# A change to a kernel

A Trainium2 kernel in Tile. Each change is traced through the code before it is run; then its result is given, and at the end why.

## The inputs

From the reference program:

~~~python
D_MODEL = 1024
BATCH = 1
SEQ = 512
DEPTH = 1
A_HEADS = 8
A_KV_HEADS = 2
A_HEAD_DIM = 64
WINDOW = 128
BLOCK = 128
B_HEADS = 8
B_NOPE_DIM = 64
B_ROPE_DIM = 32
B_V_DIM = 64
B_Q_RANK = 768
B_KV_RANK = 256
ROPE_THETA = 10000.0
N_GROUPS = 4
EXPERTS_PER_GROUP = 8
N_EXPERTS = N_GROUPS * EXPERTS_PER_GROUP
EXPERT_FF = 256
TOP_K_IN_GROUP = 2
LN_EPS = 1e-5
RMS_EPS = 1e-6
DEEPNORM_ALPHA = (2 * DEPTH) ** 0.25
DEEPNORM_BETA = (8 * DEPTH) ** -0.25
A_Q_COLS = A_HEADS * A_HEAD_DIM
A_KV_COLS = A_KV_HEADS * A_HEAD_DIM
A_WIDTH = A_HEADS * A_HEAD_DIM
B_WIDTH = B_HEADS * B_V_DIM
MIX_WIDTH = A_WIDTH + B_WIDTH
IN_SPLITS = (A_Q_COLS,
             A_Q_COLS + A_KV_COLS,
             A_Q_COLS + 2 * A_KV_COLS,
             A_Q_COLS + 2 * A_KV_COLS + B_Q_RANK,
             A_Q_COLS + 2 * A_KV_COLS + B_Q_RANK + B_KV_RANK)
IN_COLS = A_Q_COLS + 2 * A_KV_COLS + B_Q_RANK + B_KV_RANK + B_ROPE_DIM
NEG_BIG = -1e30
_drawn_inputs = setup_inputs
def setup_inputs(seed: int = 0) -> dict:
    key = jax.random.key(seed)
    ks = jax.random.split(key, 26)
    L, D = DEPTH, D_MODEL
    f32 = jnp.float32
    def nrm(k, shape, scale):
        return jax.random.normal(k, shape, f32) * scale
    offs = jax.random.randint(ks[1], (BATCH, 1), 0, 4096, dtype=jnp.int32)
    positions = jnp.arange(SEQ, dtype=jnp.int32)[None, :] + offs
    return {
        "x": nrm(ks[0], (BATCH, SEQ, D), 1.0),
        "positions": positions,
        "ln_emb_g": 1.0 + nrm(ks[2], (D,), 0.02),
        "ln_emb_b": nrm(ks[3], (D,), 0.02),
        "w_in": nrm(ks[4], (L, D, IN_COLS), D ** -0.5),
        "a_sink": nrm(ks[5], (L, A_HEADS), 1.0),
        "q_a_norm_g": 1.0 + nrm(ks[6], (L, B_Q_RANK), 0.02),
        "w_q_b": nrm(ks[7], (L, B_Q_RANK, B_HEADS * (B_NOPE_DIM + B_ROPE_DIM)), B_Q_RANK ** -0.5),
        "kv_a_norm_g": 1.0 + nrm(ks[8], (L, B_KV_RANK), 0.02),
        "w_kv_b": nrm(ks[9], (L, B_KV_RANK, B_HEADS * (B_NOPE_DIM + B_V_DIM)), B_KV_RANK ** -0.5),
        "out_norm_a_g": 1.0 + nrm(ks[10], (L, A_WIDTH), 0.02),
        "out_norm_b_g": 1.0 + nrm(ks[11], (L, B_WIDTH), 0.02),
        "w_out": nrm(ks[12], (L, MIX_WIDTH, D), MIX_WIDTH ** -0.5 * DEEPNORM_BETA),
        "ln_attn_g": 1.0 + nrm(ks[13], (L, D), 0.02),
        "ln_attn_b": nrm(ks[14], (L, D), 0.02),
        "w_group": nrm(ks[15], (L, D, N_GROUPS), D ** -0.5),
        "b_group": nrm(ks[16], (L, N_GROUPS), 0.01),
        "w_expert": nrm(ks[17], (L, D, N_EXPERTS), D ** -0.5),
        "b_expert": nrm(ks[18], (L, N_EXPERTS), 0.01),
        "w_gate": nrm(ks[19], (L, N_EXPERTS, D, EXPERT_FF), D ** -0.5),
        "w_up": nrm(ks[20], (L, N_EXPERTS, D, EXPERT_FF), D ** -0.5),
        "w_down": nrm(ks[21], (L, N_EXPERTS, EXPERT_FF, D), EXPERT_FF ** -0.5 * DEEPNORM_BETA),
        "ln_ffn_g": 1.0 + nrm(ks[22], (L, D), 0.02),
        "ln_ffn_b": nrm(ks[23], (L, D), 0.02),
    }
def setup_inputs(seed=0):
    import zlib
    import numpy as np
    out = dict(_drawn_inputs(seed))
    spreads = {}
    factors = {'a_sink': 8.0,
     'q_a_norm_g': 5.322,
     'kv_a_norm_g': 4.053,
     'out_norm_a_g': 42.89,
     'out_norm_b_g': 45.474,
     'b_group': 27.894,
     'b_expert': 8.0,
     'ln_ffn_g': 22.529,
     'ln_ffn_b': 23.212}
    for name, (base, spread) in spreads.items():
        noise = np.random.default_rng([zlib.crc32(name.encode()), seed]).standard_normal(out[name].shape)
        drawn = base * np.exp(spread * noise) if base else spread * noise
        out[name] = __import__('jax').numpy.asarray(drawn.astype(out[name].dtype))
    for name, factor in factors.items():
        out[name] = (out[name] * factor).astype(out[name].dtype)
    return out
~~~

## The kernel

This version passes the check below. Parts that the changes do not touch are left out, as marked.

~~~python
from collections import deque
from contextlib import ExitStack
import numpy as np
import concourse.bass as bass
import concourse.bacc as bacc
import concourse.tile as tile
from concourse.bass import ds
from concourse import mybir
from concourse.bass_utils import run_bass_kernel_spmd
F32 = mybir.dt.float32
F32R = mybir.dt.float32r
BF16 = mybir.dt.bfloat16
I32 = mybir.dt.int32
AF = mybir.ActivationFunctionType
ALU = mybir.AluOpType
AX = mybir.AxisListType
P = 128
S = 512
D = 1024
NT = S // P
NK = D // P
H = 8
NE = 32
FF = 256
CAP = 64
NCOMB = 2
LN_EPS = 1e-5
RMS_EPS = 1e-6
ALPHA = 2.0 ** 0.25
BIG = 1e30
C_ID = 0
C_IOTA = C_ID + 128
C_TOK = C_IOTA + CAP
C_DESC = C_TOK + NT
C_CAPS = C_DESC + NE
C_KEEP = C_CAPS + 7
C_MASK = C_KEEP
C_TRI = C_MASK + 384
C_INVA = C_TRI + 128
C_INVB = C_INVA + 32
C_N = C_INVB + 16
# ... lines 42 to 57 left out
def f32v(ap):
    return ap.bitcast(F32)
def build(tc, A, out, dbg=None):
    nc = tc.nc
    V, SC, PO, PE, SY = nc.vector, nc.scalar, nc.gpsimd, nc.tensor, nc.sync
    top = ExitStack()
    def pool(stack, name, bufs=1, side="left", space=None):
        if space is None:
            return stack.enter_context(tc.tile_pool(name=name, bufs=bufs, side=side, reuse_waits="tile"))
        return stack.enter_context(tc.tile_pool(name=name, bufs=bufs, space=space, reuse_waits="tile"))
    def dump(name, ap):
        if dbg is not None and name in dbg:
            SY.dma_start(out=dbg[name], in_=ap)
    yd = nc.dram_tensor("moe_rows", (2 * S, D), F32, kind="Internal").ap()
    side = deque()
    def tick(width=1):
        for g in list(side)[:width]:
            try:
                next(g)
            except StopIteration:
                side.remove(g)
    with top:
# ... lines 80 to 82 left out
        z = [hp.tile([P, D], F32, name=f"z{t}") for t in range(NT)]
        Mb = [hp.tile([P, NE], BF16, name=f"Mb{t}") for t in range(NT)]
        cnti = hp.tile([P, NE // 2 + 1], I32, name="cnti")
        cmb = [hp.tile([P, NE, 3], F32R, name=f"cmb{t}") for t in range(NT)]
        posm = [hp.tile([P, NE], F32, name=f"posm{t}") for t in range(NT)]
        m1 = pool(top, "m1")
        qall = m1.tile([P, NT, H, P], F32R, name="qall", tag="gu2")
        kall = m1.tile([P, 2, 2, S], F32R, name="kall", tag="dn2")
        vas = ExitStack()
        vap = pool(vas, "va")
        va0 = vap.tile([P, NT, P], F32, name="va0")
# ... lines 94 to 100 left out
        cst = cp.tile([P, C_KEEP], F32, name="cst")
        xs = []
        def load_x(t):
            x_ = lp.tile([P, D], F32, name="xt", bufs=3)
            for i in range(2):
                SY.dma_start(out=x_[:, 512 * i:512 * i + 512], in_=A["x"][0, t * P:(t + 1) * P, 512 * i:512 * i + 512])
            xs.append(x_)
        def bvec(pl, src, n, name):
            t = pl.tile([P, n], F32, name=name)
            SY.dma_start(out=t, in_=src.partition_broadcast(P))
            return t
# ... lines 112 to 114 left out
        SY.dma_start(out=cst, in_=A["cst"][:, :C_KEEP])
        def chunk_load(pieces):
            n = sum(w for _, w in pieces)
            hs = []
            for kk in range(2):
                wf = wp.tile([P, 4, 512], F32, name="wf", bufs=2)
# ... lines 121 to 126 left out
                wh = wp.tile([P, 4, 512], F32R, name="wh", bufs=2)
                wl = wp.tile([P, 4, 512], F32R, name="wl", bufs=2)
# ... lines 129 to 136 left out
        mhalf = cp.tile([P, 4], F32, name="mhalf")
        V.memset(mhalf, -0.5)
        def rsqrt(dst, src, mul, eps, post=None):
            n = dst.shape[-1]
            t = small.tile([P, n], F32, name="rsq_t")
            V.tensor_scalar(t, src, mul, eps, ALU.mult, ALU.add)
            if post is None:
                PO.tensor_tensor(dst, t, mhalf[:, :n], ALU.pow)
            else:
                t2 = small.tile([P, n], F32, name="rsq_t2")
                PO.tensor_tensor(t2, t, mhalf[:, :n], ALU.pow)
                V.tensor_scalar(dst, t2, post, None, ALU.mult)
        def ln_stats(src):
            st = small.tile([P, 2, 6], F32, name="ln_st")
            for i in range(2):
                V.bn_stats(st[:, i, :], src[:, 512 * i:512 * i + 512])
            mv = small.tile([P, 2], F32, name="ln_mv")
            V.bn_aggr(mv, st.rearrange("p a b -> p (a b)"))
            rs = small.tile([P, 1], F32, name="ln_rs")
            rsqrt(rs, mv[:, 1:2], 1.0, LN_EPS)
            return mv, rs
        def layer_norm(src, dst, g, b, tmp, parts=1):
            mv, rs = ln_stats(src)
            w = D // parts
            for i in range(parts):
                sl = slice(w * i, w * i + w)
                V.scalar_tensor_tensor(tmp[:, sl], src[:, sl], mv[:, 0:1], g[:, sl], ALU.subtract, ALU.mult)
                V.scalar_tensor_tensor(dst[:, sl], tmp[:, sl], rs, b[:, sl], ALU.mult, ALU.add)
        def split(src, hi, lo, ev=None):
            SC.copy(hi, src)
            (ev or V).tensor_tensor(lo, src, f32v(hi), ALU.subtract)
        def mm3(ps, ah, al, bh, bl, first, last):
            PE.matmul(ps, ah, bh, start=first, stop=False)
            PE.matmul(ps, ah, bl, start=False, stop=False)
            PE.matmul(ps, al, bh, start=False, stop=last)
        t1s = ExitStack()
        ps = pool(t1s, "ps", bufs=1, space=bass.MemoryType.PSUM)
        def pmm():
            return ps.tile([P, 512], F32, name="pmm", bufs=2)
        def pwo():
            return ps.tile([P, 512], F32, name="pwo", bufs=2)
        def ptr(dt=F32):
            return ps.tile([P, 512], dt, name="ptr", bufs=2)
        def pac():
            return ps.tile([P, 512], F32, name="pac", bufs=1)
        sidet = [["psd"], 0]
        def psd():
            sidet[1] += 1
            tag = sidet[0][sidet[1] % len(sidet[0])]
            return ps.tile([P, 512], F32, name="psd", tag=tag, bufs=2 if tag in ("ptr", "pmm") else 1)
        flip = [0]
        def pproj():
            flip[0] += 1
            return pwo() if flip[0] % 2 else pmm()
        hth = hpl.tile([P, NK, S], F32R, name="hth")
        htl = hpl.tile([P, NK, S], F32R, name="htl")
        chunks = []
        for t in range(NT):
# ... lines 195 to 198 left out
            tmp = lp.tile([P, D], F32, name="lnt")
# ... lines 200 to 213 left out
        cst2 = tp.tile([P, C_N - C_INVA], F32, name="cst2")
        SY.dma_start(out=cst2, in_=A["cst"][:, C_INVA:])
        posi = tp.tile([P, NT], I32, name="posi")
        SY.dma_start(out=posi, in_=A["positions"][0].rearrange("(t p) -> p t", p=P))
        posf = tp.tile([P, NT], F32, name="posf")
        V.tensor_copy(posf, posi)
        NF = 48
        ang = tp.tile([P, NT, NF], F32, name="ang")
# ... lines 222 to 224 left out
        kf = tp.tile([P, NT, NF], F32, name="kf")
        MAGIC = 12582912.0
# ... lines 227 to 235 left out
        hpi = tp.tile([P, 1], F32, name="hpi")
        V.memset(hpi, float(np.pi / 2))
        sn = tp.tile([P, NT, NF], F32, name="sn")
        cs = tp.tile([P, NT, NF], F32, name="cs")
        SC.activation(sn, ang, AF.Sin)
        V.scalar_tensor_tensor(ang, ang, -1.0, ang, ALU.mult, ALU.max)
        SC.activation(cs, ang, AF.Sin, bias=hpi, scale=-1.0)
        def rope_tab(o, n, mul, nm):
            ct = cqp.tile([P, NT, 2, n], F32, name=f"ct{nm}")
            st = cqp.tile([P, NT, 2, n], F32, name=f"st{nm}")
            for j in range(2):
                V.tensor_scalar(ct[:, :, j, :], cs[:, :, o:o + n], mul, None, ALU.mult)
                V.tensor_scalar(st[:, :, j, :], sn[:, :, o:o + n], mul if j else -mul, None, ALU.mult)
            return ct, st
# ... lines 250 to 252 left out
        def rope(dst, src, tab, t, nh, n, scr, scale=None):
            ct, st = tab
            w = 2 * n
            t1 = scr.tile([P, nh, w], F32, name="rp1")
            t2 = scr.tile([P, nh, w], F32, name="rp2")
# ... lines 258 to 273 left out
        rbias = cp.tile([P, 36], F32, name="rbias")
        SY.dma_start(out=rbias[:, 0:4], in_=A["b_group"][0].partition_broadcast(P))
        SY.dma_start(out=rbias[:, 4:36], in_=A["b_expert"][0].partition_broadcast(P))
        gq = cp.tile([P, 6], F32, name="gq")
        gkv = cp.tile([P, 2], F32, name="gkv")
        goa = cp.tile([P, 4], F32, name="goa")
        gob = cp.tile([P, 4], F32, name="gob")
        SY.dma_start(out=gq, in_=A["q_a_norm_g"][0].rearrange("(k p) -> p k", p=P))
        SY.dma_start(out=gkv, in_=A["kv_a_norm_g"][0].rearrange("(k p) -> p k", p=P))
        SY.dma_start(out=gob, in_=A["out_norm_b_g"][0].rearrange("(k p) -> p k", p=P))
        SY.dma_start(out=goa, in_=A["out_norm_a_g"][0].rearrange("(k p) -> p k", p=P))
        identr = cqp.tile([P, P], F32R, name="identr")
        V.tensor_copy(identr, ident)
        zr = tp.tile([P, D], F32, name="zr")
# ... lines 288 to 291 left out
        cth = cqp.tile([P, 8, S], F32R, name="cth")
        ctl = cqp.tile([P, 8, S], F32R, name="ctl")
        ssq = [cqp.tile([P, 4], F32, name=f"ssq{t}") for t in range(NT)]
        rq = [cqp.tile([P, 2], F32, name=f"rq{t}") for t in range(NT)]
        krr = [cqp.tile([P, 32], F32, name=f"krr{t}") for t in range(NT)]
# ... lines 297 to 299 left out
        def chunk(ch):
            n, hs = ch
            for t in range(NT):
                pp = pproj()
                for k in range(NK):
                    wh, wl = hs[k // 4]
                    mm3(pp[:, :n], hth[:, k, t * P:(t + 1) * P], htl[:, k, t * P:(t + 1) * P],
                        wh[:, k % 4, :n], wl[:, k % 4, :n], k == 0, k == NK - 1)
                yield t, pp
        def low_rank(t, pp, kk):
            cq_ = scr.tile([P, 512], F32, name="cqt")
            SC.copy(cq_, pp)
            pt = ptr()
            for k in range(4):
                PE.transpose(pt[:, k * P:(k + 1) * P], cq_[:, k * P:(k + 1) * P], ident)
            o = (slice(None), slice(4 * kk, 4 * kk + 4), slice(t * P, (t + 1) * P))
            split(pt.rearrange("p (a b) -> p a b", a=4), cth[o], ctl[o])
        for t, pp in chunk(chunks[0]):
            jk = scr.tile([P, 512], BF16, name="junk")
            SC.activation(jk, pp, AF.Square, accum_out=ssq[t][:, 0:1])
            low_rank(t, pp, 0)
        for t, pp in chunk(chunk_load([(1280, 512)])):
            for j in range(2):
                jk = scr.tile([P, 512], BF16, name="junk")
# ... lines 324 to 329 left out
        for t, pp in chunk(chunk_load([(1792, 32), (512, 256)])):
            rope(krr[t].unsqueeze(1), pp[:, 0:32].unsqueeze(1), tabb, t, 1, 16, scr)
            kr_ = scr.tile([P, 2, 64], F32, name="kar")
            rope(kr_, pp[:, 32:160].rearrange("p (a b) -> p a b", a=2), tabk, t, 2, 32, scr)
            SC.copy(va0[:, t], pp[:, 160:288])
            k2 = scr.tile([P, 2, 2, 2, 64], F32R, name="ka2")
# ... lines 336 to 346 left out
        for t, pp in chunk(chunk_load([(0, 512)])):
            qr_ = scr.tile([P, H, 64], F32, name="qar")
            rope(qr_, pp.rearrange("p (a b) -> p a b", a=H), tabq, t, H, 32, scr)
            q2 = scr.tile([P, H, 2, 64], F32R, name="qa2")
# ... lines 351 to 361 left out
        kth = bp.tile([96, H, S], F32R, name="kth")
        ktl = bp.tile([96, H, S], F32R, name="ktl")
        qth = bp.tile([96, H, S], F32R, name="qth")
        qtl = bp.tile([96, H, S], F32R, name="qtl")
        vb = [bp.tile([P, H, 64], F32, name=f"vb{t}") for t in range(NT)]
# ... lines 367 to 369 left out
        def wprep(dram, g, nk, c0, n):
            hi = w2.tile([P, 6, 384], F32R, name="w2h", bufs=1)
            lo = w2.tile([P, 6, 384], F32R, name="w2l", bufs=1)
            hi, lo = [x_.rearrange("p a b -> p (a b)")[:, :nk * n]
                      .rearrange("p (a b) -> p a b", a=nk) for x_ in (hi, lo)]
            for k in range(nk):
                wf = w2.tile([P, 512], F32, name="wf2", bufs=3)
                SY.dma_start(out=wf[:, :n], in_=dram[k * P:(k + 1) * P, c0:c0 + n])
                SC.activation(hi[:, k, :], wf[:, :n], AF.Copy, scale=g[:, k:k + 1])
                V.scalar_tensor_tensor(lo[:, k, :], wf[:, :n], g[:, k:k + 1], f32v(hi[:, k, :]),
                                       ALU.mult, ALU.subtract)
            return hi, lo
        def heads(src, hi, lo, c, t):
            pt = ptr()
            for i in range(4):
                PE.transpose(pt[:96, i * P:(i + 1) * P], src[:, i, :], ident)
            o = (slice(None), slice(4 * c, 4 * c + 4), slice(t * P, (t + 1) * P))
            split(pt[:96].rearrange("p (a b) -> p a b", a=4), hi[o], lo[o])
        for c in range(2):
            wh, wl = wprep(A["w_kv_b"][0], gkv, 2, 512 * c, 512)
            for t in range(NT):
                ts_ = slice(t * P, (t + 1) * P)
                kt_ = scr.tile([P, 4, 96], F32, name="ktok")
# ... lines 393 to 402 left out
        for c in range(2):
            wh, wl = wprep(A["w_q_b"][0], gq, 6, 384 * c, 384)
            for t in range(NT):
                ts_ = slice(t * P, (t + 1) * P)
                qt_ = scr.tile([P, 4, 96], F32, name="qtok")
# ... lines 408 to 418 left out
        woh = m2.tile([P, 4, D], F32R, name="wobh", tag="h2h")
        wol = m2.tile([P, 4, D], F32R, name="wobl", tag="gu0")
# ... lines 421 to 423 left out
        va = scr.tile([P, NT, P], F32, name="va", bufs=1)
        PO.tensor_copy(va, va0)
        mask = scr.tile([P, 384], F32, name="mask", bufs=1)
        SY.dma_start(out=mask, in_=A["cst"][:, C_MASK:C_MASK + 384])
        def wout(hi, lo, r0, g, pl, tags):
            for k in range(4):
                wf = pl.tile([P, D], F32, name="wfo", tag=tags[k % 2], bufs=1)
                SY.dma_start(out=wf, in_=A["w_out"][0, r0 + k * P:r0 + (k + 1) * P, :])
                SC.activation(hi[:, k, :], wf, AF.Copy, scale=g[:, k:k + 1])
                V.scalar_tensor_tensor(lo[:, k, :], wf, g[:, k:k + 1], f32v(hi[:, k, :]), ALU.mult, ALU.subtract)
            return hi, lo
        def finish(t, po, wo):
            woh, wol = wo
            oh = scr.tile([P, 4, P], F32R, name="aoh", bufs=2)
            ol = scr.tile([P, 4, P], F32R, name="aol", bufs=2)
            split(po.rearrange("p (a b) -> p a b", a=4), oh, ol)
            sq = scr.tile([P, 4, P], F32, name="asq", bufs=1)
            SC.activation(sq.rearrange("p a b -> p (a b)"), po, AF.Square)
            s1 = scr.tile([P, P], F32, name="asum", bufs=1)
            V.tensor_reduce(s1, sq.rearrange("p a b -> p b a"), AX.X, ALU.add)
            yield
            for c in range(2):
                pp = pwo()
                for k in range(4):
                    mm3(pp, oh[:, k, :], ol[:, k, :], woh[:, k, 512 * c:512 * c + 512],
                        wol[:, k, 512 * c:512 * c + 512], k == 0, k == 3)
                    if k == 1:
                        if c == 0:
                            sp = psd()
                            PE.matmul(sp[:, 0:1], s1, iota1[:, 0:1], start=True, stop=True)
                            rr = small.tile([P, 1], F32, name="rr")
                            rsqrt(rr, sp[:, 0:1], 1.0 / 512, RMS_EPS)
                        yield
                zc = z[t][:, 512 * c:512 * c + 512]
                V.scalar_tensor_tensor(zc, pp, rr, zc, ALU.mult, ALU.add)
                yield
        def normed(pr, den, n, eng):
            rc = small.tile([P, 1], F32, name="rc")
            V.reciprocal(rc, den)
            eng.tensor_scalar(pr[:, :n], pr[:, :n], rc, None, ALU.mult)
            return pr
        def scores_b(t, h):
            sp = pmm()
            ts_ = slice(t * P, (t + 1) * P)
            mm3(sp, qth[:, h, ts_], qtl[:, h, ts_], kth[:, h, :], ktl[:, h, :], True, True)
            nm = small.tile([P, 1], F32, name="bnm")
            V.tensor_reduce(nm, sp, AX.X, ALU.max, negate=True)
            pr = scr.tile([P, S + 1], F32, name="pr", bufs=3)
            den = small.tile([P, 1], F32, name="den")
            SC.activation(pr[:, :S], sp, AF.Exp, bias=nm, accum_out=den)
            return normed(pr, den, S, V if h % 2 else PO)
        def scores_a(t, h):
            k0, k1 = max(0, t - 1), min(NT, t + 2)
            nk = (k1 - k0) * P
            mo = P if t == 0 else 0
            g = h // 4
            sp = pmm()
            PE.matmul(sp[:, :nk], qa[t][:, h, :], kah[:, g, k0 * P:k1 * P], start=True, stop=False)
            PE.matmul(sp[:, :nk], qa[t][:, h, :], kal[:, g, k0 * P:k1 * P], start=False, stop=True)
            sm = scr.tile([P, 385], F32, name="sm", bufs=2)
            nm = small.tile([P, 1], F32, name="anm")
            V.tensor_tensor_reduce(sm[:, :nk], sp[:, :nk], mask[:, mo:mo + nk], 1.0,
                                   nsink[:, h:h + 1], ALU.add, ALU.min, nm)
            PO.tensor_copy(sm[:, nk:nk + 1], nsink[:, h:h + 1])
            pr = scr.tile([P, S + 1], F32, name="pr", bufs=3)
            den = small.tile([P, 1], F32, name="den")
            SC.activation(pr[:, :nk + 1], sm[:, :nk + 1], AF.Exp, bias=nm, scale=-1.0, accum_out=den)
            return normed(pr, den, nk, V)
        def probs_t(pr, n, ev):
            pt = ptr()
            for k in range(n):
                PE.transpose(pt[:, k * P:(k + 1) * P], pr[:, k * P:(k + 1) * P], ident)
            pT = scr.tile([P, S], F32, name="pT", bufs=4)
            ev(pT[:, :n * P], pt[:, :n * P])
            return pT
        def attend(units, done, hook=lambda i: None, width=1, evs=(SC.copy, V.tensor_copy)):
            prs, pts = {}, {}
            n = len(units)
            for i in range(n + 3):
# ... lines 503 to 505 left out
                if 2 <= i < n + 2:
                    pts[i - 2] = probs_t(prs.pop(i - 2), units[i - 2][5], evs[i % 2])
                if i >= 4 and i % 2 == 0:
                    (t, h0, _, vfn, k0, nk), h1 = units[i - 4], units[i - 3][1]
                    if h0 == 0:
                        po = pac()
                    pp = pts.pop(i - 4), pts.pop(i - 3)
                    for k in range(nk):
                        for j, h in enumerate((h0, h1)):
                            PE.matmul(po[64 * j:64 * j + 64, h0 // 2 * P:h0 // 2 * P + P], vfn(k0 + k, h),
                                      pp[j][:, k * P:(k + 1) * P], start=(k == 0), stop=(k == nk - 1))
                    if h1 == H - 1:
# ... lines 518 to 520 left out
        wob = wout(woh, wol, 512, gob, bp, ("wf0", "wf1"))
        attend([(t, h, scores_b, lambda k, h: vb[k][:, h, :], 0, NT) for t in range(NT) for h in range(H)],
               lambda t, po: side.append(finish(t, po, wob)))
        bst.close()
        vas.close()
        m4 = pool(top, "m4")
        pieces = {0: (m2, m3), 1: (m4, m4), 2: (m1, m1)}
        def load_pair(e0, slots, last=False):
            ws = []
            for i in range(2):
                pg, pd = pieces[slots[i]]
                gu = pg.tile([P, 2, 8, FF], F32, name=f"w_gu{slots[i]}", tag=f"gu{slots[i]}")
                dn = pd.tile([P, 2, D], F32, name=f"w_dn{slots[i]}", tag=f"dn{slots[i]}")
                ws.append((gu, dn))
            def src(w, i):
                w = w[0, ds(e0 + i, 1)] if not isinstance(e0, int) else w[0, e0 + i:e0 + i + 1]
                return w.rearrange("o (p k) f -> p (o k) f", p=P)
            def load_gu(i):
                for k, nm in enumerate(("w_gate", "w_up")):
                    SY.dma_start(out=ws[i][0][:, k], in_=src(A[nm], i))
            def load_dn(parts):
                w = D // parts
                for n in range(parts):
                    sl = slice(w * n, w * n + w)
                    for i in range(2):
                        SY.dma_start(out=ws[i][1][:, :, sl], in_=src(A["w_down"], i)[:, :, sl])
            load_gu(1)
            if last:
                return ws, lambda: (load_gu(0), load_dn(2))
            load_dn(1)
            load_gu(0)
            return ws
        als = ExitStack()
        wop = pool(als, "woa")
        rp_ = pool(als, "route")
        woah = wop.tile([P, 4, D], F32R, name="woah")
        woal = wop.tile([P, 4, D], F32R, name="woal")
        woa = wout(woah, woal, 0, goa, rp_, ("lng2", "lnb2"))
        lg2 = bvec(rp_, A["ln_attn_g"][0], D, "lng2")
        lb2 = bvec(rp_, A["ln_attn_b"][0], D, "lnb2")
        wr = rp_.tile([P, NK, 36], F32, name="wr")
        SY.dma_start(out=wr[:, :, 0:4], in_=A["w_group"][0].rearrange("(k p) g -> p k g", p=P))
        SY.dma_start(out=wr[:, :, 4:36], in_=A["w_expert"][0].rearrange("(k p) g -> p k g", p=P))
        trif = rp_.tile([P, P], F32, name="trif")
        SY.dma_start(out=trif, in_=A["cst"][:, C_TRI:C_TRI + P])
        tri = rp_.tile([P, P], BF16, name="tri")
        V.tensor_copy(tri, trif)
        onesb = rp_.tile([P, P], BF16, name="onesb")
        V.memset(onesb, 1.0)
        def rt_(n, nm):
            return rp_.tile([P, n], F32, name=nm, bufs=2)
        def first(vals, n, mx, nm):
            c_ = rt_(n, f"fc{n}")
            V.scalar_tensor_tensor(c_, vals, mx, desc[:, NE - n:], ALU.is_equal, ALU.mult)
            m_ = rt_(1, f"fm{n}")
            V.tensor_reduce(m_, c_, AX.X, ALU.max)
            o_ = rt_(n, nm)
            V.tensor_scalar(o_, c_, m_, None, ALU.is_equal)
            return o_
        h2 = {}
        wait = 3
        def finish_a(t, po):
            yield from finish(t, po, woa)
            if t == 0:
                h2["h"] = m2.tile([P, NT, D], F32R, name="h2hi", tag="h2h")
            last = t == NT - 1
            dump(f"za{t}", z[t])
            mv, rs = ln_stats(z[t])
            zt = rp_.tile([P, D], F32, name="zt", bufs=2)
            nb = small.tile([P, 1], F32, name="ln_nb")
            V.scalar_tensor_tensor(nb, mv[:, 0:1], -1.0, rs, ALU.mult, ALU.mult)
            for i in range(2):
                sl = slice(512 * i, 512 * i + 512)
                SC.activation(zt[:, sl], z[t][:, sl], AF.Identity, scale=rs, bias=nb)
                V.tensor_tensor(zt[:, sl], zt[:, sl], lg2[:, sl], ALU.mult)
                (V if last else PO).tensor_tensor(zt[:, sl], zt[:, sl], lb2[:, sl], ALU.add)
            dump(f"h2{t}", zt)
            for _ in range(wait):
                yield
            hT = rp_.tile([P, NK, P], F32, name="h2T", bufs=1)
            for kk in range(2):
                pt = psd()
                for k in range(4):
                    PE.transpose(pt[:, k * P:(k + 1) * P], zt[:, (4 * kk + k) * P:(4 * kk + k + 1) * P], ident)
                (V.tensor_copy if last and kk else SC.copy)(hT[:, 4 * kk:4 * kk + 4, :],
                                                            pt.rearrange("p (a b) -> p a b", a=4))
            hh = h2["h"][:, t]
            SC.copy(hh, zt)
            h2l[t] = hp.tile([P, D], F32R, name=f"h2l{t}", tag=f"z{t}")
            (V if last else PO).tensor_tensor(h2l[t], zt, f32v(hh), ALU.subtract)
            yield
            pl = psd()
            for k in range(NK):
                PE.matmul(pl[:, 0:36], hT[:, k, :], wr[:, k, :], start=(k == 0), stop=(k == NK - 1))
            lgt = rp_.tile([P, 36], F32, name="lgt", bufs=2)
            V.tensor_tensor(lgt, pl[:, 0:36], rbias, ALU.add)
            yield
            gl, el = lgt[:, 0:4], lgt[:, 4:36]
            gn = rt_(1, "gn")
            V.tensor_reduce(gn, gl, AX.X, ALU.max, negate=True)
            gm = rt_(1, "gm")
            V.tensor_reduce(gm, gl, AX.X, ALU.max)
            ge = rt_(4, "ge")
            gs_ = rt_(1, "gs")
            SC.activation(ge, gl, AF.Exp, bias=gn, accum_out=gs_)
            G = first(gl, 4, gm, "G")
            V.tensor_scalar(G, G, 1.0, BIG, ALU.subtract, ALU.mult)
            em = rt_(NE, "em")
            V.tensor_tensor(em.rearrange("p (a b) -> p a b", a=4), el.rearrange("p (a b) -> p a b", a=4),
                            G.unsqueeze(2).to_broadcast([P, 4, 8]), ALU.add)
            mm = rt_(2, "mm")
            V.tensor_reduce(mm[:, 0:1], em, AX.X, ALU.max)
            M1 = first(em, NE, mm[:, 0:1], "M1")
            V.scalar_tensor_tensor(em, M1, -3e38, em, ALU.mult, ALU.add)
            V.tensor_reduce(mm[:, 1:2], em, AX.X, ALU.max)
            M2 = first(em, NE, mm[:, 1:2], "M2")
            V.tensor_tensor(Mb[t], M1, M2, ALU.add)
            yield
            pc = psd()
            for u in range(t):
                PE.matmul(pc[:, 0:NE], onesb, Mb[u], start=(u == 0), stop=False)
            PE.matmul(pc[:, 0:NE], tri, Mb[t], start=(t == 0), stop=True)
            V.scalar_tensor_tensor(posm[t], pc[:, 0:NE], 1.0, Mb[t], ALU.add, ALU.mult)
            yield
            e2 = rt_(1, "e2")
            V.tensor_tensor(e2, mm[:, 1:2], mm[:, 0:1], ALU.subtract)
            SC.activation(e2, e2, AF.Exp)
            dn = rt_(1, "dn")
            V.scalar_tensor_tensor(dn, e2, 1.0, gs_, ALU.add, ALU.mult)
            w2 = rt_(2, "w2")
            V.reciprocal(w2[:, 0:1], dn)
            V.tensor_tensor(w2[:, 1:2], w2[:, 0:1], e2, ALU.mult)
            V.scalar_tensor_tensor(cmb[t][:, :, 0], M2, 512.0, toks[:, t:t + 1].to_broadcast([P, NE]),
                                   ALU.mult, ALU.add)
            wc = rt_(NE, "wc")
            V.tensor_scalar(wc, M1, w2[:, 0:1], None, ALU.mult)
            V.scalar_tensor_tensor(wc, M2, w2[:, 1:2], wc, ALU.mult, ALU.add)
            V.tensor_copy(cmb[t][:, :, 1], wc)
            V.tensor_tensor(cmb[t][:, :, 2], wc, f32v(cmb[t])[:, :, 1], ALU.subtract)
            if last:
                pn = psd()
                for u in range(NT):
                    PE.matmul(pn[:, 0:NE], onesb, Mb[u], start=(u == 0), stop=(u == NT - 1))
                pm_ = rt_(NE // 2, "pm")
                V.tensor_reduce(pm_, pn[:, 0:NE].rearrange("p (a b) -> p a b", b=2), AX.X, ALU.max)
                ge_ = rp_.tile([P, NE // 2, 7], F32, name="pge", bufs=1)
                V.tensor_tensor(ge_, pm_.unsqueeze(2).to_broadcast([P, NE // 2, 7]),
                                caps.unsqueeze(1).to_broadcast([P, NE // 2, 7]), ALU.is_gt)
                cf = rt_(NE // 2 + 1, "cf")
                V.tensor_reduce(cf[:, 0:NE // 2], ge_, AX.X, ALU.add)
                V.tensor_reduce(cf[:, NE // 2:], cf[:, 0:NE // 2], AX.X, ALU.max)
                V.tensor_copy(cnti, cf)
        h2l = {}
        units = []
        for t in range(NT):
            k0, k1 = max(0, t - 1), min(NT, t + 2)
            units += [(t, h, scores_a, lambda k, h: va[:, k, 64 * (h // 4):64 * (h // 4) + 64], k0, k1 - k0)
                      for h in range(H)]
        def hook(i):
            if i == 12:
                h2["w0"] = load_pair(0, (0, 1))
# ... lines 682 to 688 left out
        ps = pool(top, "ps2", space=bass.MemoryType.PSUM)
        wk = pool(top, "work2", bufs=2, side="right")
        m5 = pool(top, "m5", side="right")
        m6 = pool(top, "m6")
        pieces.update({3: (m6, m6), 4: (m6, m6), 5: (m5, m5)})
        RING = 6
        def select(pos):
            sel = []
            for t in range(NT):
                n = pos[t].shape[-1]
                sl = wk.tile([P, 4, CAP], F32R, name="sel", bufs=8)
                V.tensor_tensor(sl[:, :n], pos[t].unsqueeze(2).to_broadcast([P, n, CAP]),
                                iota1.unsqueeze(1).to_broadcast([P, n, CAP]), ALU.is_equal)
                sel.append(sl.rearrange("p a b -> p (a b)")[:, :n * CAP])
            return sel
        def gather(sel):
            xT = []
            n = sel[0].shape[-1]
            for j2 in range(4):
                x_ = wk.tile([P, 2, 4 * CAP], F32, name="xT", bufs=8)
                pg = ps.tile([P, 2, 4 * CAP], F32, name="p_g", bufs=2)
                for jj in range(2):
                    j = 2 * j2 + jj
                    for t in range(NT):
                        PE.matmul(pg[:, jj, :n], h2["h"][:, t, j::8], sel[t], start=(t == 0), stop=False)
                        PE.matmul(pg[:, jj, :n], h2l[t][:, j::8], sel[t], start=False, stop=(t == NT - 1))
                (SC.copy if j2 % 2 else V.tensor_copy)(x_[:, :, :n], pg[:, :, :n])
                xT.append(x_)
            return xT
        def places(sel, cm):
            pi = ps.tile([P, 16], F32, name="p_i", bufs=1)
            for t in range(NT):
                PE.matmul(pi[:, 0:6], sel[t], cm[t].rearrange("p a b -> p (a b)"), start=(t == 0), stop=(t == NT - 1))
            pis = wk.tile([P, 6], F32, name="pis", bufs=2)
            V.tensor_copy(pis, pi[:, 0:6])
            row = wk.tile([P, 1], F32, name="row", bufs=3)
            wsl = wk.tile([P, 1], F32, name="wsl", bufs=3)
            for i in range(2):
                hs = slice(64 * i, 64 * i + 64)
                V.tensor_copy(row[hs], pis[hs, 3 * i:3 * i + 1])
                V.tensor_tensor(wsl[hs], pis[hs, 3 * i + 1:3 * i + 2], pis[hs, 3 * i + 2:3 * i + 3], ALU.add)
            return row, wsl
        def rows(row):
            idx = wk.tile([P, 1], I32, name="idx", bufs=6)
            tt = wk.tile([P, 1], F32, name="idt", bufs=3)
            V.tensor_scalar(tt, row, 0.0, 4096.0, ALU.is_equal, ALU.mult)
            V.scalar_tensor_tensor(idx, row, -1.0, tt, ALU.add, ALU.add)
            return idx
        def hidden(xT, ws, q=0, meanwhile=lambda: None):
            pg = ps.tile([P, 2, FF], F32, name="p_gu", bufs=2)
            for j in range(8):
                for i in range(2):
                    PE.matmul(pg[64 * i:64 * i + 64], xT[j // 2][:, j % 2, 64 * (2 * q + i):64 * (2 * q + i) + 64],
                              ws[i][0][:, :, j, :], start=(j == 0), stop=(j == 7))
            hid = wk.tile([P, FF], F32, name="hid", bufs=1)
            SC.activation(hid, pg[:, 0, :], AF.Silu)
            V.tensor_tensor(hid, hid, pg[:, 1, :], ALU.mult)
            meanwhile()
            pt = ps.tile([P, 2, P], F32, name="p_t", bufs=1)
            for j in range(2):
                PE.transpose(pt[:, j, :], hid[:, j::2], ident)
            hT = wk.tile([P, 2, P], F32, name="hidT", bufs=1)
            V.tensor_copy(hT, pt)
            return hT
        def down(hT, ws, put):
            for n in range(2):
                py = ps.tile([P, 512], F32, name="p_y", bufs=2)
                for j in range(2):
                    for i in range(2):
                        PE.matmul(py[64 * i:64 * i + 64, :], hT[:, j, 64 * i:64 * i + 64],
                                  ws[i][1][:, j, 512 * n:512 * n + 512], start=(j == 0), stop=(j == 1))
                put(slice(512 * n, 512 * n + 512), py)
        def scatter(hT, ws, place, slot):
            y = pieces[slot][0].tile([P, D], F32, name="y", tag=f"gu{slot}")
            row, wsl = place
            idx = rows(row)
            def put(sl, py):
                if sl.start:
                    SC.mul(y[:, sl], py, wsl)
                else:
                    V.tensor_scalar(y[:, sl], py, wsl, None, ALU.mult)
            down(hT, ws, put)
            PO.indirect_dma_start(out=yd, out_offset=bass.IndirectOffsetOnAxis(ap=idx[:, :1], axis=0),
                                  in_=y, in_offset=None, bounds_check=2 * S - 1, oob_is_err=False)
        def slots(p):
            return (2 * p) % RING, (2 * p + 1) % RING
        NP = NE // 2
        ND = NP - NCOMB
        ws = {0: h2["w0"]}
        for p in (1, 2):
            ws[p] = load_pair(2 * p, slots(p))
        def two_pairs(p):
            sel = select([posm[t][:, 2 * p:2 * p + 4] for t in range(NT)])
            return sel, gather(sel)
        nxt = two_pairs(0)
        for p in range(ND):
            q = p % 2
            if q == 0:
                sel, xT = nxt
            pl = places([s_[:, P * q:P * q + P] for s_ in sel], [cmb[t][:, 2 * p:2 * p + 2] for t in range(NT)])
            scatter(hidden(xT, ws[p], q), ws[p], pl, slots(p)[0])
            if p + 3 < NP - 1:
                ws[p + 3] = load_pair(2 * p + 6, slots(p + 3))
            if q == 0:
                nxt = two_pairs(p + 2)
            if p == ND - 2:
                ws[NP - 1], load_rest = load_pair(NE - 2, slots(NP - 1), True)
        free = slots(ND - 1)
        nmax = nc.values_load(cnti[0:1, NP:NP + 1], min_val=0, max_val=S // CAP)
        with tc.If(nmax > 0):
            with tc.For_i(0, NP) as p_:
                more = nc.values_load(cnti[0:1, ds(p_, 1)], min_val=0, max_val=S // CAP)
                off = wk.tile([P, 1], F32, name="off", bufs=1)
                V.memset(off, 0.0)
                with tc.For_i(0, more) as r_:
                    V.tensor_scalar(off, off, float(CAP), None, ALU.add)
                    pos2, cmb2 = [], []
                    for t in range(NT):
                        a_ = wk.tile([P, 2], F32, name=f"pos2{t}", bufs=1)
                        V.tensor_copy(a_, posm[t][:, ds(p_ * 2, 2)])
                        V.tensor_scalar(a_, a_, off, None, ALU.subtract)
                        b_ = wk.tile([P, 2, 3], F32R, name=f"cmb2{t}", bufs=1)
                        V.tensor_copy(b_, f32v(cmb[t])[:, ds(p_ * 2, 2)])
                        pos2.append(a_)
                        cmb2.append(b_)
                    sel2 = select(pos2)
                    xT2 = gather(sel2)
                    w_ = load_pair(p_ * 2, free)
                    scatter(hidden(xT2, w_), w_, places(sel2, cmb2), free[0])
        def ring(slot, part, shape, dt, nm):
            pl = pieces[slot][0 if part == "gu" else 1]
            return pl.tile(shape, dt, name=nm, tag=f"{part}{slot}")
        top.enter_context(tc.manual_schedule(engines={V.engine, SC.engine, SY.engine, PE.engine, PO.engine}))
        s0, s1 = free
        rows1 = ring(s1, "gu", [P, NT, D], F32, "rows1")
        rows0 = ring(s0, "gu", [P, NT, D], F32, "rows0")
        gb = ring(s0, "dn", [P, 2, D], F32, "gb3")
        tl = ring(s1, "dn", [P, 2 * D], F32R, "tl")
        for t in range(NT):
            for k, r in enumerate((rows0, rows1)):
                SY.dma_start(out=r[:, t], in_=yd[S * k + t * P:S * k + (t + 1) * P, :])
        for i, nm in enumerate(("ln_ffn_g", "ln_ffn_b")):
            SY.dma_start(out=gb[:, i], in_=A[nm][0].partition_broadcast(P))
        load_rest()
        idr = tl[:, S * NCOMB:S * NCOMB + P]
        V.tensor_copy(idr, ident)
        def last_places(p, sel):
            se = [s_[:, P * (p % 2):P * (p % 2) + P] for s_ in sel]
            wsl = places(se, [cmb[t][:, 2 * p:2 * p + 2] for t in range(NT)])[1]
            pt = ps.tile([P, S], F32R, name="p_t", bufs=1)
            for t in range(NT):
                PE.transpose(pt[:, t * P:(t + 1) * P], se[t], idr)
            sT = tl[:, S * (p - ND):S * (p - ND) + S]
            SC.copy(sT, f32v(pt))
            return sT, wsl
        def weighted(p, place, hT, y2):
            wsl = place[1]
            def put(sl, py):
                n = sl.start // 512
                SC.activation(y2[0][n], py, AF.Copy, scale=wsl)
                V.scalar_tensor_tensor(y2[1][n], py, wsl, f32v(y2[0][n]), ALU.mult, ALU.subtract)
            down(hT, ws[p], put)
            return place[0], y2
        def halves(t):
            return [[t[:, k, 512 * n:512 * n + 512] for n in range(2)] for k in range(2)]
        def total(t):
            PO.tensor_tensor(rows0[:, t], rows0[:, t], rows1[:, t], ALU.add)
            for hl in (h2["h"][:, t], h2l[t]):
                V.scalar_tensor_tensor(rows0[:, t], f32v(hl), ALPHA, rows0[:, t], ALU.mult, ALU.add)
        parts = []
        sel, xT = nxt
        pls = [last_places(ND, sel), last_places(ND + 1, sel)]
        hT = hidden(xT, ws[ND], 0)
        y2 = ring(slots(ND)[0], "gu", [P, 2, D], F32R, "y2")
        parts.append(weighted(ND, pls[0], hT, halves(y2)))
        for t in range(NT):
            total(t)
        ah = ring(s1, "gu", [P, NT, D], F32R, "acch")
        al = ring(slots(ND)[1], "gu", [P, NT, D], F32R, "accl")
        for t in range(NT):
            split(rows0[:, t], ah[:, t], al[:, t], PO if t % 2 else V)
        pzs = {}
        def pz_first(t):
            tags = (("p_g", 2), ("p_g", 2)), (("p_gu", 2), ("p_gu", 2)), (("p_t", 1), ("p_i", 1)), (("p_y", 2), ("p_y", 2))
            pzs[t] = [ps.tile([P, 512], F32, name="pz", tag=tg, bufs=b) for tg, b in tags[t]]
            for n, pz in enumerate(pzs[t]):
                sl = slice(512 * n, 512 * n + 512)
                PE.matmul(pz, idr, ah[:, t, sl], start=True, stop=False)
                PE.matmul(pz, idr, al[:, t, sl], start=False, stop=False)
                for i in range(NCOMB - 1):
                    pz_part(t, n, i, False)
        def pz_part(t, n, i, last):
            sT, y2 = parts[i]
            for k in range(2):
                PE.matmul(pzs[t][n], sT[:, t * P:(t + 1) * P], y2[k][n], start=False, stop=last and k == 1)
        pz_first(0)
        hT = hidden(xT, ws[ND + 1], 1)
        pz_first(1)
        pz_first(2)
        y2 = ring(slots(ND + 1)[0], "gu", [P, 2, D], F32R, "y2")
        parts.append(weighted(ND + 1, pls[1], hT, halves(y2)))
        pz_first(NT - 1)
        o = ring(s0, "gu", [P, NT, D], F32, "o")
        pend = deque()
        for t in range(NT):
            sm = small.tile([P, 2], F32, name="ln_sum")
            for n in range(2):
                pz_part(t, n, NCOMB - 1, True)
                SC.activation(o[:, t, 512 * n:512 * n + 512], pzs[t][n], AF.Copy, accum_out=sm[:, n:n + 1])
            nm = small.tile([P, 1], F32, name="ln_nm")
            V.tensor_scalar(nm, sm[:, 0:1], sm[:, 1:2], -1.0 / D, ALU.add, ALU.mult)
            jk = wk.tile([P, D], BF16, name="jk", tag="xT", bufs=8)
            sq = small.tile([P, 1], F32, name="ln_sq")
            SC.activation(jk, o[:, t], AF.Square, bias=nm, accum_out=sq)
            if pend:
                pend.popleft()()
            V.scalar_tensor_tensor(o[:, t], o[:, t], nm, gb[:, 0], ALU.add, ALU.mult)
            def end(t=t, sq=sq):
                rs = small.tile([P, 1], F32, name="ln_rs")
                rsqrt(rs, sq, 1.0 / D, LN_EPS)
                for n in range(2):
                    sl = slice(512 * n, 512 * n + 512)
                    V.scalar_tensor_tensor(o[:, t, sl], o[:, t, sl], rs, gb[:, 1, sl], ALU.mult, ALU.add)
                    SY.dma_start(out=out[0, t * P:(t + 1) * P, sl], in_=o[:, t, sl])
            pend.append(end)
        while pend:
            pend.popleft()()
_INS = ["x", "positions", "ln_emb_g", "ln_emb_b", "w_in", "a_sink", "q_a_norm_g", "w_q_b", "kv_a_norm_g", "w_kv_b",
        "out_norm_a_g", "out_norm_b_g", "w_out", "ln_attn_g", "ln_attn_b", "w_group", "b_group", "w_expert",
        "b_expert", "w_gate", "w_up", "w_down", "ln_ffn_g", "ln_ffn_b"]
def kernel(**inputs):
    nc = bacc.Bacc("TRN2", target_bir_lowering=False, num_devices=1)
    arrays, aps = {}, {}
    for name in _INS:
        a = np.ascontiguousarray(inputs[name])
        arrays[f"in_{name}"] = a
        aps[name] = nc.dram_tensor(f"in_{name}", a.shape, mybir.dt.from_np(a.dtype), kind="ExternalInput").ap()
    c = shape_constants()
    arrays["cst"] = c
    aps["cst"] = nc.dram_tensor("cst", c.shape, F32, kind="ExternalInput").ap()
    out = nc.dram_tensor("out", (1, S, D), F32, kind="ExternalOutput").ap()
    with tile.TileContext(nc, schedule_with_timeline_sim=True) as tc:
        build(tc, aps, out)
    r = run_bass_kernel_spmd(nc, [arrays], core_ids=[0])
    return r.results[0]["out"]
~~~

## The check

Each version is built for the chip and then run in the instruction-level simulator with its race detector on. The run must end, and the outputs must be finite and agree with the reference within bounds. A version can fail by a data race, a semaphore race, a deadlock, NaN or inf, wrong values, a read of memory that it has not written, or a refusal by the build. The simulator fills memory that was never written with NaN and refuses most reads of bytes that still belong to an earlier tile. Tile gives a tile its slot at its first write; tiles of one tag take their slots in the order in which the code first writes them, while other ready work may be reordered; a deadlock over slots is found when the kernel is built.

## Change 1, to the kernel above

~~~diff
--- before.py
+++ after.py
@@ -538,16 +538,14 @@
             def load_gu(i):
                 for k, nm in enumerate(("w_gate", "w_up")):
                     SY.dma_start(out=ws[i][0][:, k], in_=src(A[nm], i))
-            def load_dn(parts):
-                w = D // parts
-                for n in range(parts):
-                    sl = slice(w * n, w * n + w)
-                    for i in range(2):
-                        SY.dma_start(out=ws[i][1][:, :, sl], in_=src(A["w_down"], i)[:, :, sl])
+            def load_dn(c0, w):
+                for i in range(2):
+                    SY.dma_start(out=ws[i][1][:, :, c0:c0 + w], in_=src(A["w_down"], i)[:, :, c0:c0 + w])
             load_gu(1)
             if last:
-                return ws, lambda: (load_gu(0), load_dn(2))
-            load_dn(1)
+                load_dn(0, 512)
+                return ws, lambda: (load_gu(0), load_dn(512, 512))
+            load_dn(0, D)
             load_gu(0)
             return ws
         als = ExitStack()
@@ -827,9 +825,9 @@
         for t in range(NT):
             for k, r in enumerate((rows0, rows1)):
                 SY.dma_start(out=r[:, t], in_=yd[S * k + t * P:S * k + (t + 1) * P, :])
+        load_rest()
         for i, nm in enumerate(("ln_ffn_g", "ln_ffn_b")):
             SY.dma_start(out=gb[:, i], in_=A[nm][0].partition_broadcast(P))
-        load_rest()
         idr = tl[:, S * NCOMB:S * NCOMB + P]
         V.tensor_copy(idr, ident)
         def last_places(p, sel):
@@ -852,49 +850,57 @@
         def halves(t):
             return [[t[:, k, 512 * n:512 * n + 512] for n in range(2)] for k in range(2)]
         def total(t):
-            PO.tensor_tensor(rows0[:, t], rows0[:, t], rows1[:, t], ALU.add)
+            (V if t > 1 else PO).tensor_tensor(rows0[:, t], rows0[:, t], rows1[:, t], ALU.add)
             for hl in (h2["h"][:, t], h2l[t]):
                 V.scalar_tensor_tensor(rows0[:, t], f32v(hl), ALPHA, rows0[:, t], ALU.mult, ALU.add)
+            split(rows0[:, t], ah[t], al[t], V if t > 1 else PO)
         parts = []
         sel, xT = nxt
         pls = [last_places(ND, sel), last_places(ND + 1, sel)]
         hT = hidden(xT, ws[ND], 0)
         y2 = ring(slots(ND)[0], "gu", [P, 2, D], F32R, "y2")
         parts.append(weighted(ND, pls[0], hT, halves(y2)))
+        ah_ = ring(s1, "gu", [P, NT, D], F32R, "acch")
+        al_ = ring(slots(ND)[1], "gu", [P, NT, D], F32R, "accl")
+        ah, al = [ah_[:, t] for t in range(NT)], [al_[:, t] for t in range(NT)]
         for t in range(NT):
             total(t)
-        ah = ring(s1, "gu", [P, NT, D], F32R, "acch")
-        al = ring(slots(ND)[1], "gu", [P, NT, D], F32R, "accl")
-        for t in range(NT):
-            split(rows0[:, t], ah[:, t], al[:, t], PO if t % 2 else V)
         pzs = {}
-        def pz_first(t):
-            tags = (("p_g", 2), ("p_g", 2)), (("p_gu", 2), ("p_gu", 2)), (("p_t", 1), ("p_i", 1)), (("p_y", 2), ("p_y", 2))
-            pzs[t] = [ps.tile([P, 512], F32, name="pz", tag=tg, bufs=b) for tg, b in tags[t]]
-            for n, pz in enumerate(pzs[t]):
-                sl = slice(512 * n, 512 * n + 512)
-                PE.matmul(pz, idr, ah[:, t, sl], start=True, stop=False)
-                PE.matmul(pz, idr, al[:, t, sl], start=False, stop=False)
-                for i in range(NCOMB - 1):
-                    pz_part(t, n, i, False)
-        def pz_part(t, n, i, last):
+        tags = {(0, 0): "p_g", (0, 1): "p_g", (1, 0): "p_i", (1, 1): "p_gu", (2, 0): "p_gu", (2, 1): "p_t",
+                (3, 0): "p_y", (3, 1): "p_y"}
+        def pz_part(t, n, i, last=False):
+            if (t, n) not in pzs:
+                tg = tags[t, n]
+                pzs[t, n] = ps.tile([P, 512], F32, name="pz", tag=tg, bufs=1 if tg in ("p_i", "p_t") else 2)
             sT, y2 = parts[i]
             for k in range(2):
-                PE.matmul(pzs[t][n], sT[:, t * P:(t + 1) * P], y2[k][n], start=False, stop=last and k == 1)
-        pz_first(0)
-        hT = hidden(xT, ws[ND + 1], 1)
-        pz_first(1)
-        pz_first(2)
+                PE.matmul(pzs[t, n], sT[:, t * P:(t + 1) * P], y2[k][n], start=(i == 0 and k == 0), stop=last and k == 1)
+        def pz_acc(t, n):
+            for a_ in (ah, al):
+                PE.matmul(pzs[t, n], idr, a_[t][:, 512 * n:512 * n + 512], start=False, stop=False)
+        early = ((0, 0), (0, 1), (1, 0))
+        for tn in early:
+            pz_part(*tn, 0)
+        def meanwhile():
+            for tn in early:
+                pz_acc(*tn)
+            pz_part(1, 1, 0)
+            pz_acc(1, 1)
+        hT = hidden(xT, ws[ND + 1], 1, meanwhile)
         y2 = ring(slots(ND + 1)[0], "gu", [P, 2, D], F32R, "y2")
+        pz_part(2, 0, 0)
+        pz_acc(2, 0)
         parts.append(weighted(ND + 1, pls[1], hT, halves(y2)))
-        pz_first(NT - 1)
+        for tn in ((2, 1), (3, 0), (3, 1)):
+            pz_part(*tn, 0)
+            pz_acc(*tn)
         o = ring(s0, "gu", [P, NT, D], F32, "o")
         pend = deque()
         for t in range(NT):
             sm = small.tile([P, 2], F32, name="ln_sum")
             for n in range(2):
                 pz_part(t, n, NCOMB - 1, True)
-                SC.activation(o[:, t, 512 * n:512 * n + 512], pzs[t][n], AF.Copy, accum_out=sm[:, n:n + 1])
+                SC.activation(o[:, t, 512 * n:512 * n + 512], pzs[t, n], AF.Copy, accum_out=sm[:, n:n + 1])
             nm = small.tile([P, 1], F32, name="ln_nm")
             V.tensor_scalar(nm, sm[:, 0:1], sm[:, 1:2], -1.0 / D, ALU.add, ALU.mult)
             jk = wk.tile([P, D], BF16, name="jk", tag="xT", bufs=8)
~~~

### Trace

**Step 1. The hunks in order.**
- `load_dn(c0, w)` replaces `load_dn(parts)`. For the last pair, columns 0..511 of both `dn` tiles (tags `dn0`, `dn1`) load inside `load_pair`; columns 512..1023 stay in the deferred lambda.
- `load_rest()` moves ahead of the two `gb` loads on the SY queue.
- `total(t)`: the add of `rows1` goes to V for t = 2, 3; a `split` into `ah[t]`, `al[t]` is appended, its subtraction on PO for t = 0, 1 and on V for t = 2, 3.
- `ah_` (tag `gu{s1}`) and `al_` (tag `gu{slots(ND)[1]}`) are created before the `total` loop; the separate split loop goes away.
- `pzs` is keyed by (t, n); the tags `p_g`, `p_i`, `p_gu`, `p_t`, `p_y` are redistributed; the y2 product now opens each group, with the identity products after it.
- Part of this work goes into `hidden`'s `meanwhile`; the rest follows it. The final loop indexes `pzs[t, n]`.

**Step 2. Slot numbers.** NE = 32, so NP = 16, NCOMB = 2, ND = 14, RING = 6. `slots(13)` = (26 % 6, 27 % 6) = (2, 3), so s0 = 2 and s1 = 3. `slots(14)` = (4, 5) and `slots(15)` = (0, 1). Hence `rows1` is in `gu3`, `rows0` in `gu2`, `gb` in `dn2`, `tl` in `dn3`, the first `y2` in `gu4`, `al_` in `gu5`, the second `y2` in `gu0`, `o` in `gu2`, and `ah_` in `gu3`. So `ah_` shares its tag with `rows1`. The pools m2, m3, m4, m1, m6, m5 are made with the default `bufs=1`, so `gu3` has one slot of NT·D·4 = 16384 bytes per partition, and both tiles fill it.

**Step 3. The weight loads.** Does the early half of `dn0`/`dn1` meet a reader of the older tile? It is issued at p = 12, after `scatter(hidden(xT, ws[12], q), ws[12], ...)`, and pair 12 has slots (24 % 6, 25 % 6) = (0, 1). The last reads of those `dn` tiles are in `down` of that scatter, traced earlier, so the release precedes the new first write. Column ranges [0, 512) and [512, 1024) together cover D, and the second arrives through `load_rest()` before `down(hT, ws[15], put)`. `load_gu(0)` writes `gu0` after `y` of pair 12, whose reader is the indirect DMA; that DMA depends on nothing later. The SY reorder has `gb` behind the weights, and `gb` waits only for `dn2` of pair 13, already consumed. These close.

**Step 4. The new `total` loop, trip t = 0.** The traced instructions are:
1. PO: `rows0[:, 0] += rows1[:, 0]`.
2. V: two `scalar_tensor_tensor` on `rows0[:, 0]`.
3. SC: `SC.copy(hi, src)`, with `hi = ah[0] = ah_[:, 0]`.
4. PO: `(ev or V).tensor_tensor(lo, src, f32v(hi), ALU.subtract)`, with `ev = PO`; it reads `ah[0]` and writes `al[0]`.

The suspicion: can item 3 start? It is the first write of `ah_`, so it takes the `gu3` slot there. That slot still holds `rows1`, and a tile is released only after all its accessors. Does `rows1` still have accessors outstanding? Yes: `total(1)`, `total(2)` and `total(3)` each read `rows1[:, t]`, and all are traced after item 3.

**Step 5. Can those later reads overtake?** Outside a manual schedule, other ready work may be reordered, and the adds for t = 1..3 could run before the copy. Here `tc.manual_schedule(engines={V.engine, SC.engine, SY.engine, PE.engine, PO.engine})` is entered before `rows1` is created, and its name and engine set put these five engines in the written order. PO's queue is then:
- add 0 (reads `rows1[:, 0]`);
- subtract 0 (reads `ah[0]`);
- add 1 (reads `rows1[:, 1]`);
- subtract 1.

Subtract 0 waits for the SC copy into `ah[0]`. That copy waits for the release of `rows1`. The release waits for add 1, which sits behind subtract 0 on PO. This is a closed cycle, using trips 0 and 1 alone.

**Step 6. A check of that cycle against V and a middle trip.** Trip 2 puts its add on V: `(V if t > 1 else PO)`. V's queue has the two ops of t = 0, the two of t = 1, then add 2. The t = 1 ops read `rows0[:, 1]`, which needs PO's add 1, itself stuck. So V stops too, and adds 2 and 3 never run. Moving adds to V does not open the cycle. Creating `ah_` before the loop matters less than its first write; in the previous text the first write came after `for t in range(NT): total(t)`, with every read of `rows1` already traced.

**Step 7. Could the slot be given sooner?** The pools carry `reuse_waits="tile"`. Its definition is not printed; the name fits a wait on the whole earlier tile. The four slices `ah_[:, t]` are views of one tile, not four allocations, so no quarter of the slot is handed over alone by the release rule. `al_` in `gu5` does not suffer this: the previous user there is `ws[14][1]`'s `gu` tile, last read by `hidden(xT, ws[ND], 0)`, before the loop.

**Step 8. PSUM places.** Banks: `p_g` 2, `p_gu` 2, `p_i` 1, `p_t` 1, `p_y` 2, eight in all.
- (0,0) and (0,1) take the `p_g` slots, whose gather outputs are already copied to `x_`.
- (1,0) takes `p_i` after both `places` copied `pis`.
- (1,1) in `meanwhile` takes the `p_gu` slot of `hidden(14)`; (2,0) takes that of `hidden(15)`, after `hid` was read.
- (2,1) takes `p_t` after the `hT` copy in `hidden(15)`.
- (3,0) and (3,1) take `p_y` after `weighted(15)`.

Each group opens with `start=(i == 0 and k == 0)` over its own full bank, then accumulates the identity products and pair 15, ending with `last and k == 1`. By the Trainium skill's PSUM page, the opening matmul clears the bits of its bank, and no other group shares that bank. No second slot cycle appears here: the early y2 products need only `sT` and `y2`, both written before.

**Step 9. Names and operands.** `ah` and `al` are bound before `total` is called, so the closure resolves. `a_[t][:, 512 * n:512 * n + 512]` is a two-dimensional F32R slice as before. PO touches only SBUF tiles in the subtraction and the add, which the ban on GpSimd access to PSUM allows. The added matmuls use existing operand kinds.

**Step 10. Weighing.** The loads, the PSUM tags and the accumulation flags close. The remaining finding is the `gu3` cycle: first write of `ah_` → release of `rows1` → add 1 on PO → subtract 0 on PO → that first write. It holds whatever the timings, under the written order per engine, and a deadlock over slots is found while the kernel is built. The residual doubt is the exact meaning of `reuse_waits="tile"`; a finer rule could admit the copy. The forecast is a deadlock at build.

Verdict before the run: it deadlocks (chance of passing: 5 in 100).

### Result

The version deadlocked.

~~~text
DeadlockException: Deadlock detected!
Tile acch_5818 (needed by I-5823, InstTensorCopy from kernel.py::166) is waiting for a slot of tag 'gu3' of pool 'm6' (bufs=1); all of that tag's slots are held by rows1_5721.
If the tiles on a line above must be live at the same time, raise bufs= for their tag or give some of them another tag.
  line 936, in kernel: with tile.TileContext(nc, schedule_with_timeline_sim=True) as tc:
~~~

## Trying a fix

Steps 4 and 5 found it: acch_5818 is `ah_`, I-5823 the copy of item 3 into `ah[0]`, rows1_5721 the holder of the one `gu3` slot. The repair must write every add of `rows1` before that copy; a separate loop does so.

~~~diff
--- before.py
+++ after.py
@@ -851,5 +851,4 @@
             return [[t[:, k, 512 * n:512 * n + 512] for n in range(2)] for k in range(2)]
         def total(t):
-            (V if t > 1 else PO).tensor_tensor(rows0[:, t], rows0[:, t], rows1[:, t], ALU.add)
             for hl in (h2["h"][:, t], h2l[t]):
                 V.scalar_tensor_tensor(rows0[:, t], f32v(hl), ALPHA, rows0[:, t], ALU.mult, ALU.add)
@@ -864,4 +863,6 @@
         al_ = ring(slots(ND)[1], "gu", [P, NT, D], F32R, "accl")
         ah, al = [ah_[:, t] for t in range(NT)], [al_[:, t] for t in range(NT)]
+        for t in range(NT):
+            (V if t > 1 else PO).tensor_tensor(rows0[:, t], rows0[:, t], rows1[:, t], ALU.add)
         for t in range(NT):
             total(t)
~~~

All four adds now precede the first split on PO and V and need only the row loads, so `rows1` is released without any split. Tiles, sizes and arithmetic stay. V meets adds 2 and 3 before the first residual sum, but no row load waits on that sum. A second fault in the rearranged PSUM groups or the split weight load could still show; their slot order recounts cleanly. Chance of passing: 88 in 100.

The patched version passed the check.

The run confirms that writing the adds first cures the fault; nothing was run on a chip. "must write every add of `rows1` before that copy" is too strong: `ah_` in a slot that `rows1` does not hold would also break the cycle. The adds of t = 2, 3 now precede the first residual sum on V, so its overlap with the later row loads is given up. Moving the splits behind the loop is another mend.

## Why change 1 failed

A tile that reuses a single-slot tag can be written first only after all accessors of the previous tile, so no such accessor may stand in an engine's queue behind work that needs the new tile. The rule comes from Tile's slot release and the written order under `tc.manual_schedule`. Before the change, the separate split loop protected these lines: it stood after all four `total` calls.

On a chip. The build stops while the instructions are being ordered, so no program exists and nothing reaches a chip.

The trace in hindsight. The forecast was right. Steps 4 and 5 decided it.

Two statements are false. Step 1 says that the part of the group work outside `meanwhile` follows it; the loop `for tn in early: pz_part(*tn, 0)` stands before that call of `hidden`. The verdict does not rest on this. Step 3 says that `gb` "waits only for `dn2` of pair 13"; after pair 13 the overflow loop's `load_pair(p_ * 2, free)`, with `free = slots(ND - 1)`, takes tag `dn2` again, so `gb` follows that tile. This is harmless: the loop's own `down` reads that tile before `gb` is written. No number changes.

Step 7 left the meaning of `reuse_waits="tile"` open; the result settles it for this case: the copy was not admitted while `rows1` held the slot. Step 5 reads the effect of `tc.manual_schedule` from its name; the message does not print PO's link, but the pass after reordering the adds agrees with it. The load split and the PSUM retagging of step 8 also stand in the patched version, which passed as a whole.

To carry over. When a tile's first write moves earlier, check whether the tile that holds its slot is still read or written by lines further on, and whether any of those accesses queues behind, or depends on, work that waits for the new tile.
